# A change to a kernel

A Trainium2 kernel in Tile for eight cores. Each change is traced through the code before it is run; then its result is given, and at the end why.

## The inputs

From the reference program:

~~~python
D_MODEL = 1024
BATCH = 1
SEQ = 1024
DEPTH = 1
D_MIX = D_MODEL
D_POOL = D_MIX // 2
D_CONV = D_MIX - D_POOL
POOL_WINDOWS = (2, 4, 8, 16)
N_POOL_GROUPS = len(POOL_WINDOWS)
POOL_GROUP = D_POOL // N_POOL_GROUPS
CONV_WIDTH = 31
N_CONV_HEADS = 4
CONV_HEAD = D_CONV // N_CONV_HEADS
D_IN = D_POOL + 2 * D_CONV
N_GROUPS = 4
EXPERTS_PER_GROUP = 8
N_EXPERTS = N_GROUPS * EXPERTS_PER_GROUP
TOP_K_FINE = 2
D_EXPERT = D_MODEL // 2
MOE_BLOCK = 128
D_PLE = 256
LN_EPS = 1e-5
DN_ALPHA = (2 * DEPTH) ** 0.25
DN_BETA = (8 * DEPTH) ** -0.25
kernel_name = "hybrid_pool_conv_hmoe_deepnorm"
_drawn_inputs = setup_float32
def setup_float32(seed: int = 0) -> dict:
    key = jax.random.key(0)
    k = jax.random.split(key, 26)
    f32 = jnp.float32
    nrm = lambda kk, shape, s: jax.random.normal(kk, shape, f32) * s
    L = DEPTH
    return {
        "x": nrm(k[0], (BATCH, SEQ, D_MODEL), 1.0),
        "p": nrm(k[1], (DEPTH, BATCH, SEQ, D_PLE), 1.0),
        "w_in": nrm(k[2], (L, D_MODEL, D_IN), D_MODEL ** -0.5),
        "w_pool_mix": nrm(k[3], (L, N_POOL_GROUPS, POOL_GROUP, POOL_GROUP), POOL_GROUP ** -0.5),
        "pool_scale": 1.0 + nrm(k[4], (L, D_POOL), 0.1),
        "w_dw": nrm(k[5], (L, CONV_WIDTH, D_CONV), CONV_WIDTH ** -0.5),
        "b_dw": nrm(k[6], (L, D_CONV), 0.01),
        "conv_ln_g": 1.0 + nrm(k[7], (L, D_CONV), 0.05),
        "conv_ln_b": nrm(k[8], (L, D_CONV), 0.01),
        "w_out": nrm(k[9], (L, D_MIX, D_MODEL), D_MIX ** -0.5 * DN_BETA),
        "ln1_g": 1.0 + nrm(k[10], (L, D_MODEL), 0.05),
        "ln1_b": nrm(k[11], (L, D_MODEL), 0.01),
        "w_coarse": nrm(k[12], (L, D_MODEL, N_GROUPS), D_MODEL ** -0.5),
        "b_coarse": nrm(k[13], (L, N_GROUPS), 0.01),
        "w_fine": nrm(k[14], (L, D_MODEL, N_EXPERTS), D_MODEL ** -0.5),
        "b_fine": nrm(k[15], (L, N_EXPERTS), 0.01),
        "w_gate": nrm(k[16], (L, N_EXPERTS, D_MODEL, D_EXPERT), D_MODEL ** -0.5),
        "w_up": nrm(k[17], (L, N_EXPERTS, D_MODEL, D_EXPERT), D_MODEL ** -0.5),
        "w_down": nrm(k[18], (L, N_EXPERTS, D_EXPERT, D_MODEL), D_EXPERT ** -0.5 * DN_BETA),
        "ln2_g": 1.0 + nrm(k[19], (L, D_MODEL), 0.05),
        "ln2_b": nrm(k[20], (L, D_MODEL), 0.01),
        "w_ple_proj": nrm(k[21], (L, D_PLE, D_MODEL), D_PLE ** -0.5 * DN_BETA),
        "w_ple_gate": nrm(k[22], (L, D_MODEL, D_MODEL), D_MODEL ** -0.5),
        "ln3_g": 1.0 + nrm(k[23], (L, D_MODEL), 0.05),
        "ln3_b": nrm(k[24], (L, D_MODEL), 0.01),
    }
def setup_float32(seed=0):
    import zlib
    import numpy as np
    out = dict(_drawn_inputs(seed))
    spreads = {}
    factors = {'b_dw': 8.0,
     'conv_ln_g': 3.51,
     'conv_ln_b': 23.682,
     'ln1_b': 4.179,
     'b_coarse': 25.034,
     'b_fine': 25.139,
     'ln2_b': 6.087,
     'ln3_b': 5.698}
    for name, (base, spread) in spreads.items():
        noise = np.random.default_rng([zlib.crc32(name.encode()), seed]).standard_normal(out[name].shape)
        drawn = base * np.exp(spread * noise) if base else spread * noise
        out[name] = __import__('jax').numpy.asarray(drawn.astype(out[name].dtype))
    for name, factor in factors.items():
        out[name] = (out[name] * factor).astype(out[name].dtype)
    return out
def setup_inputs():
    return {k: jnp.asarray(v).astype(jnp.bfloat16) for k, v in setup_float32(0).items()}
~~~

## The kernel

This version passes the check below. Parts that the changes do not touch are left out, as marked.

~~~python
import concourse.bass as bass
import concourse.tile as tile
from concourse import mybir
from concourse.libnrt import CoreAddress, logical_to_physical_core_id
from concourse.replica_groups import get_dma_mask_from_physical
BF = mybir.dt.bfloat16
F32 = mybir.dt.float32
I32 = mybir.dt.int32
U32 = mybir.dt.uint32
ACT = mybir.ActivationFunctionType
ALU = mybir.AluOpType
AX = mybir.AxisListType
ALPHA = 2.0 ** 0.25
EPS = 1e-5
NC = 8
T = 128
HALO = 30
XW = T + HALO
BLK = 16
GROUPS = [list(range(8))]
ARMS = 512
def input_shard_spec():
    return {"p": (None, None, ("core_a", "core_b", "hbm"), None)}
def kernel(tc, ins, outs):
# ... lines 25 to 30 left out
    with sb_cm as sb, ps_cm as ps:
        def T_(shape, dt, name, tag=None, bufs=1):
            return sb.tile(shape, dt, name=name, tag=tag or name, bufs=bufs)
        def PA(shape, dt, name):
            return ps.tile(shape, dt, name=name, tag="A", bufs=4)
        def PC(name):
            return ps.tile([128, 512], F32, name=name, tag="C", bufs=4)
        sync_dep = mybir.DependencyInfo(mybir.DependencyClass.Sync, mybir.DependencyReason.DATA)
        chain = []
        def bulk(out, in_, depth=2, after=None):
            i = nc.sync.dma_start(out=out, in_=in_)
            if len(chain) >= depth:
                tc.add_manual_dep(i.ins, chain[-depth].ins.name, sync_dep, reason="bulk load depth")
            if after is not None:
                tc.add_manual_dep(i.ins, after.ins.name, sync_dep, reason="bulk load gate")
            chain.append(i)
            return i
        E = mybir.EngineType
        FIXED = {E.PE, E.DVE, E.Activation, E.Pool, E.SP}
        ms = tc.manual_schedule(engines=FIXED)
        ms.__enter__()
        w_in = ins["w_in"][0]
        win = [T_([128, 8, 512], BF, f"win{j}", tag=f"w3{j}") for j in range(3)]
        def load_win(j, h, eng=None):
            src = w_in[h * 512:(h + 1) * 512, j * 512:(j + 1) * 512].rearrange("(k p) c -> p k c", p=128)
            dst = win[j][:, 4 * h:4 * h + 4]
            if eng is not None:
                eng.dma_start(out=dst, in_=src)
            else:
                nc.sync.dma_start(out=dst, in_=src)
        wdw = T_([31, 512], BF, "wdw", tag="dw")
        nc.scalar.dma_start(out=wdw[:], in_=ins["w_dw"][0])
        load_win(2, 0, nc.scalar)
        pidu = T_([128, 1], U32, "pidu")
        nc.scalar.dma_start(out=pidu[:], in_=nc.partition_id_tensor[0:1, 0:1].partition_broadcast(128))
        RW = 2 * 1024
        rows = T_([1, RW + 512 + 36], BF, "rows", tag="YR")
        nc.scalar.dma_start(out=rows[:, RW:RW + 512], in_=ins["b_dw"][:, :])
        pid = nc.sync.partition_id()
        x_sb = T_([T, 1024], BF, "x_sb", tag="a2")
        xh_sb = T_([HALO, 1024], BF, "xh_sb", tag="b2")
        x2 = ins["x"][0]
        nc.sync.dma_start(out=x_sb[:], in_=x2[bass.ds(pid * T, T), :])
        hoff = (pid + 7) % 8
        nc.sync.dma_start(out=xh_sb[:], in_=x2[bass.ds(hoff * T + (T - HALO), HALO), :])
        load_win(2, 1)
        load_win(1, 0)
        load_win(1, 1)
        vec = T_([12, 128], BF, "vec")
        r = 0
        for nm in ("conv_ln_g", "conv_ln_b", "pool_scale"):
            nc.sync.dma_start(out=vec[r:r + 4, :], in_=ins[nm][0].rearrange("(r c) -> r c", c=128))
            r += 4
        load_win(0, 0)
        load_win(0, 1)
        wpm = T_([128, 4, 128], BF, "wpm")
        nc.sync.dma_start(out=wpm[:], in_=ins["w_pool_mix"][0].rearrange("g c d -> c g d"))
        wout = T_([128, 8, 1024], BF, "wout", tag="RC")
        w_out = ins["w_out"][0].rearrange("(k p) c -> p k c", p=128)
        bulk(wout[:, 0:4], w_out[:, 0:4])
        bulk(wout[:, 4:8], w_out[:, 4:8])
        wg, wu, wd = [], [], []
        def load_expert(le, after=None, part=(0, 1, 2)):
            for j, (lst, nm, k) in enumerate(((wg, "w_gate", 8), (wu, "w_up", 8), (wd, "w_down", 4))):
                if j not in part:
                    continue
                dst = T_([128, k, 4096 // k], BF, f"e{le}{j}", tag=f"w{le}{j}")
                lst.append(dst)
                sv = ins[nm][0][bass.ds(pid + 8 * le, 1)].rearrange("o (k p) c -> p (o k) c", p=128)
                for h in range(2):
                    kk = slice(h * k // 2, (h + 1) * k // 2)
                    bulk(dst[:, kk], sv[:, kk], depth=4, after=after)
        load_expert(0)
        load_expert(1, part=(0, 1))
        vec2 = T_([16, 128], BF, "vec2")
        for i, nm in enumerate(("ln2_g", "ln2_b")):
# ... lines 107 to 121 left out
        def load_small(n):
            for o, i in small[:n]:
                nc.gpsimd.dma_start(out=o, in_=i)
            del small[:n]
        ident = T_([128, 128], BF, "ident")
        g.memset(ident[:], 1.0)
        g.affine_select(out=ident[:], in_=ident[:], pattern=[[-1, 128]], compare_op=ALU.is_equal, fill=0.0, base=0, channel_multiplier=1)
        ones = T_([1, 128], BF, "ones")
# ... lines 130 to 133 left out
        v.tensor_scalar(aI[:, 0], ident[:], ALPHA, None, ALU.mult)
        v.scalar_tensor_tensor(out=aI[:, 1], in0=ident[:], scalar=ALPHA, in1=aI[:, 0], op0=ALU.mult, op1=ALU.subtract)
        mhalf = T_([128, 1], F32, "mhalf")
        v.memset(mhalf[:], -0.5)
        dum = T_([128, 1], F32, "dum")
        s.activation(dum[:], mhalf[:], ACT.Silu)
        def warm(n):
            wz = PA([128, 4, 128], F32, "wz")
            for _ in range(n):
                t.matmul(wz[:], lhsT=ident[:], rhs=ident[:].unsqueeze(1).to_broadcast([128, 4, 128]), start=True, stop=True)
        cum = T_([128, 128], BF, "cum")
        g.memset(cum[:], 1.0)
        g.affine_select(out=cum[:], in_=cum[:], pattern=[[1, 128]], compare_op=ALU.is_gt, fill=0.0, base=0, channel_multiplier=-1)
# ... lines 147 to 150 left out
        invc = T_([128, 4, 128], F32, "invc", tag="sg", bufs=2)
        def rsqrt(dst, var):
            v.tensor_scalar(dst, var, EPS, None, ALU.add)
            g.tensor_tensor(dst, dst, mhalf[:], ALU.pow)
        warm(4)
        wdwT = T_([128, 4, 31], BF, "wdwT")
        pw = PA([128, 4, 32], BF, "pw")
        for m in range(4):
            t.transpose(pw[:, m, 0:31], wdw[:, m * 128:(m + 1) * 128], ident[0:31, 0:31])
        v.tensor_scalar(wdwT[:], pw[:, :, 0:31], 0.5, None, ALU.mult)
        warm(5)
        diag = [T_([128, 31, 128], BF, f"diag{m}", tag=f"RB{m}") for m in range(4)]
        def diag_pool(m, k0, k1):
            g.affine_select(out=diag[m][:, k0:k1], in_=wdwT[:, m, k0:k1].unsqueeze(2).to_broadcast([128, k1 - k0, 128]),
                            pattern=[[0, k1 - k0], [-1, 128]], compare_op=ALU.is_equal, fill=0.0, base=0, channel_multiplier=1)
        def diag_dve(m, k0, k1):
            v.tensor_tensor(diag[m][:, k0:k1], ident[:].unsqueeze(1).to_broadcast([128, k1 - k0, 128]),
                            wdwT[:, m, k0:k1].unsqueeze(2).to_broadcast([128, k1 - k0, 128]), ALU.mult)
# ... lines 169 to 190 left out
        iot = T_([128, 32], F32, "iot")
# ... lines 192 to 202 left out
        def zmm(j):
            pz = [PA([128, XW], F32, f"pz{m}") for m in range(4)]
            for h in range(2):
                for m in range(4):
                    for k in range(4 * h, 4 * h + 4):
                        t.matmul(pz[m][:], lhsT=win[j][:, k, m * 128:(m + 1) * 128], rhs=xT[:, k, :], start=(k == 0), stop=(k == 7))
            return pz
        pm = [PC("pm0"), PC("pm1")]
# ... lines 211 to 224 left out
        rs = T_([128, 4], F32, "rs")
        xh = T_([128, 4, 128], BF, "xh", tag="aT", bufs=2)
        catT = T_([128, 8, 128], BF, "catT", tag="i2")
        vcol = T_([128, 12], F32, "vcol")
        vcol2 = T_([128, 16], F32, "vcol2")
        sa = T_([128, 4, XW], F32, "sa", tag="f2")
        sall = T_([128, 6, XW], F32, "sall", tag="B2")
        s4, s8, s16 = sall[:, 0:3], sall[:, 3:5], sall[:, 5:6]
        pl = T_([128, 4, 128], F32, "pl", tag="sg", bufs=2)
        plb = T_([128, 4, 128], BF, "plb", tag="aT", bufs=2)
        def conv(m):
            pcs[m] = PC("pc")
            for k in range(31):
                t.matmul(pcs[m][:, 0:128], lhsT=uT[:, m, k:k + 128], rhs=diag[m][:, k], start=(k == 0), stop=False)
            t.matmul(pcs[m][:, 0:128], lhsT=ones[:], rhs=rows[:, RW + m * 128:RW + (m + 1) * 128], start=False, stop=True)
        def head_stats(m):
            v.bn_stats(st6[:, m], pcs[m][:, 0:128])
            v.bn_aggr(mv[:, m], st6[:, m])
            rsqrt(rs[:, m:m + 1], mv[:, m, 1:2])
        def head_apply(m):
            v.tensor_scalar(xh[:, m], pcs[m][:, 0:128], mv[:, m, 0:1], rs[:, m:m + 1], ALU.subtract, ALU.mult)
        def head_out(m):
            pt = PA([128, 128], BF, "pt")
            t.transpose(pt[:], xh[:, m], ident[:])
            s.activation(catT[:, 4 + m], pt[:], ACT.Silu, scale=vcol[:, m:m + 1], bias=vcol[:, 4 + m:5 + m])
        def mixmm(k, ns=(0, 1)):
            for n in ns:
                t.matmul(pm[n][:], lhsT=catT[:, k, :], rhs=wout[:, k, n * 512:(n + 1) * 512], start=False, stop=(k == 7))
        conv(0)
        pv = PA([128, 12], BF, "pv")
        t.transpose(pv[:], vec[:], ident[0:12, 0:12])
        v.tensor_copy(vcol[:], pv[:])
        pz = zmm(0)
        for m in range(4):
            s.copy(up[:, m], pz[m][:])
        head_stats(0)
        head_apply(0)
# ... lines 262 to 269 left out
        for i, src in enumerate((sa[:, 0], s4[:, 0], s8[:, 0], s16[:, 0])):
# ... lines 271 to 276 left out
        conv(3)
        pp = PA([128, 4, 128], F32, "pp")
        for i in range(4):
            t.matmul(pp[:, i], lhsT=wpm[:, i], rhs=plb[:, i], start=True, stop=True)
        head_out(2)
        v.tensor_tensor(catT[:, 0:4], pp[:], vcol[:, 8:12].unsqueeze(2).to_broadcast([128, 4, 128]), ALU.mult)
        gpk = T_([128, 8], F32, "gpk")
        g.tensor_copy(gpk[:], gbpk[:, 0])
        wrg = T_([128, 8, 36], F32, "wrg", tag="f2")
        g.tensor_tensor(wrg[:], wr[:], gpk[:].unsqueeze(2).to_broadcast([128, 8, 36]), ALU.mult)
        bbc = T_([128, 8, 128], BF, "bbc", tag="d2")
        g.tensor_copy(bbc[:], gbpk[:, 1].unsqueeze(2).to_broadcast([128, 8, 128]))
        wrh = T_([128, 2, 8, 36], BF, "wrh", tag="dw")
        mixmm(4)
        mixmm(5)
        head_stats(3)
        head_apply(3)
        for k in range(4):
            mixmm(k, (0,))
        mixmm(6, (0,))
        mixmm(0, (1,))
        head_out(3)
        v.tensor_copy(wrh[:, 0], wrg[:])
        v.tensor_tensor(wrh[:, 1], wrg[:], wrh[:, 0], ALU.subtract)
        mixmm(1, (1,))
        mixmm(2, (1,))
        mixmm(7, (0,))
        mixmm(3, (1,))
        mixmm(6, (1,))
        mixmm(7, (1,))
        CW = 256 + 8
        xs0 = T_([128, 2, 8, CW], BF, "xs0", tag="RB0")
        xs1 = T_([128, 8, 512], BF, "xs1", tag="RB1")
        xr0 = T_([128, 2, 8, CW], BF, "xr0", tag="RB2")
        xr1 = T_([128, 8, 512], BF, "xr1", tag="RB3")
        g.memset(xs0[:, :, :, 256:], 0.0)
        cc_cm = tc.collective(replica_groups=GROUPS, shared_outs=[xr0[:], xr1[:]], sems=3, stream="d")
        cc = cc_cm.__enter__()
        pbr = PA([128, 36], F32, "pbr")
        for k in range(8):
            t.matmul(pbr[:], lhsT=bbc[:, k], rhs=wr[:, k], start=(k == 0), stop=False)
        t.matmul(pbr[:], lhsT=ones[:], rhs=rows[:, RW + 512:RW + 548], start=False, stop=True)
        gb01 = T_([128, 2, 1024], BF, "gb01", tag="V")
        gb = [gb01[:, 0], gb01[:, 1]] + [T_([128, 1024], BF, f"gb{i}")[:] for i in range(2, 6)]
        def gbcast(i, n):
            pb = PA([128, 512], F32, "pb")
            t.matmul(pb[:], lhsT=ones[:], rhs=rows[:, i * 1024 + n * 512:i * 1024 + (n + 1) * 512], start=True, stop=True)
            s.copy(gb[i][:, n * 512:(n + 1) * 512], pb[:])
        for n in range(2):
            for i in range(2):
                gbcast(i, n)
        warm(4)
        def ln_stats(src, tagp):
            st = T_([128, 2, 6], F32, tagp + "st")
            mv1 = T_([128, 2], F32, tagp + "mv")
            for n in range(2):
                v.bn_stats(st[:, n], src[n][:])
            return finish_stats(st, mv1, tagp)
        def finish_stats(st, mv1, tagp):
            v.bn_aggr(mv1[:], st[:])
            r1 = T_([128, 2], F32, tagp + "rs")
            rsqrt(r1[:, 0:1], mv1[:, 1:2])
            v.tensor_scalar(r1[:, 1:2], mv1[:, 0:1], r1[:, 0:1], -1.0, ALU.mult, ALU.mult)
            return mv1, r1
        def ln_apply(dst, src, mv1, r1):
            v.tensor_scalar(dst[:, 0:512], src[0][:], mv1[:, 0:1], r1[:, 0:1], ALU.subtract, ALU.mult)
            s.activation(dst[:, 512:1024], src[1][:], ACT.Identity, scale=r1[:, 0:1], bias=r1[:, 1:2])
        mv1, r1 = ln_stats(pm, "l1")
        xb = T_([128, 1024], BF, "xb", tag="i2")
        ln_apply(xb, pm, mv1, r1)
        hb = []
        for n in range(2):
            sl = slice(n * 512, (n + 1) * 512)
            ht = T_([128, 512], F32, "ht", tag="sg", bufs=2)
            hb.append(T_([128, 512], BF, f"hb{n}", tag=("ut", "dw")[n]))
            g.tensor_mul(ht[:], xb[:, sl], gb01[:, 0, sl])
            g.tensor_add(hb[n][:], ht[:], gb01[:, 1, sl])
        rbias = T_([128, 36], F32, "rbias")
        v.tensor_copy(rbias[:], pbr[:])
        ph = [PA([128, 4, 128], BF, "ph") for _ in range(2)]
        for k in range(8):
            t.transpose(ph[k // 4][:, k % 4], xb[:, k::8], ident[:])
        warm(1)
        hT = T_([128, 8, 128], BF, "hT", tag="d2")
        v.tensor_copy(hT[:, 0:4], ph[0][:])
        s.copy(hT[:, 4:8], ph[1][:])
        pr = PA([128, 36], F32, "pr")
        for k in range(8):
            for q in range(2):
                t.matmul(pr[:], lhsT=hT[:, k], rhs=wrh[:, q, k], start=(q == 0 and k == 0), stop=(q == 1 and k == 7))
        warm(3)
        L = T_([128, 36], F32, "L")
        v.tensor_add(L[:], pr[:], rbias[:])
        cm = T_([128, 2], F32, "cm")
        v.tensor_reduce(cm[:, 0:1], L[:, 0:4], AX.X, ALU.max)
        ng = T_([128, 4], F32, "ng")
        v.tensor_scalar(ng[:], L[:, 0:4], cm[:, 0:1], -1e30, ALU.is_lt, ALU.mult)
# ... lines 374 to 379 left out
        v.tensor_scalar(mask[:], fmf, m8[:, 1:2], None, ALU.is_ge)
        pp_ = PA([128, 32], F32, "ppos")
        t.matmul(pp_[:], lhsT=cum[:], rhs=mask[:], start=True, stop=True)
        pcnt = PA([128, 32], F32, "pcnt")
        t.matmul(pcnt[:], lhsT=allones[:], rhs=mask[:], start=True, stop=True)
        warm(1)
        oh = T_([128, 2, 2, 8, 2, BLK], BF, "oh", tag="e2")
        posv = pp_[:].rearrange("p (h l S) -> p h S l", S=8, h=2)
        def onehot(eng, src, b, h):
            eng.tensor_tensor(oh[:, b, h], src[:, h].unsqueeze(3).to_broadcast([128, 8, 2, BLK]),
                            iot[:, b * BLK:(b + 1) * BLK].unsqueeze(1).unsqueeze(1).to_broadcast([128, 8, 2, BLK]), ALU.is_equal)
        ys = T_([128, 8, 1024], BF, "ys", tag="RC")
        yr = T_([128, 8, 1024], BF, "yr", tag="YR")
        onehot(v, posv, 0, 0)
        onehot(v, posv, 0, 1)
        s.copy(xs0[:, 0, :, 256:260], pcnt[:].rearrange("p (l S) -> p S l", S=8))
        pos = T_([128, 32], F32, "pos")
        s.copy(pos[:], pp_[:])
        poss = pos[:].rearrange("p (h l S) -> p h S l", S=8, h=2)
        def send(i, xs_, xr_):
            return cc.remote_dma_broadcast_einops(xr_, xs_, remote_sem=cc.sems[i], rearrange="R P S F -> S P R F")
        for h in range(2):
            for k2 in range(4):
                pd = PA([128, 2, 8, 32], F32, "pd")
                for j in range(2):
                    k = 2 * k2 + j
                    t.matmul(pd[:, j], lhsT=hb[k // 4][:, (k % 4) * 128:(k % 4 + 1) * 128], rhs=oh[:, 0, h].rearrange("p S l a -> p (S l a)"), start=True, stop=True)
                (v.tensor_copy if k2 % 2 else s.copy)(xs0[:, h, :, k2 * 64:(k2 + 1) * 64].rearrange("p S (k c) -> p k S c", k=2), pd[:])
            inc = send(h, xs0[:, h], xr0[:, h])
            if h == 0:
                load_expert(1, cc.last_trigger, part=(2,))
        for h in range(2):
            cc.wait_inc(cc.sems[h], inc, acquire=[xr0[:, h]])
        load_expert(2, cc.last_trigger)
        def gateup(b, le):
            def rhs(k):
                if b == 0:
                    c = k * 32 + (le % 2) * BLK
                    return xr0[:, le // 2, :, c:c + BLK]
                c = k * 64 + le * BLK
                return xr1[:, :, c:c + BLK]
            return ffn_in(wg[le], wu[le], rhs)
        def ffn_in(wg_, wu_, rhs):
            pg = PA([128, 4, 128], F32, "pg")
            pu = PA([128, 4, 128], F32, "pu")
            for dst, w in ((pg, wg_), (pu, wu_)):
                for m in range(4):
                    for k in range(8):
                        t.matmul(dst[:, m], lhsT=w[:, k, m * 128:(m + 1) * 128], rhs=rhs(k), start=(k == 0), stop=(k == 7))
            sg = sb.tile([128, 512], F32, name="sg", tag="sg", bufs=2)
            s.activation(sg[:], pg[:].rearrange("p m c -> p (m c)"), ACT.Silu)
            aT = sb.tile([128, 4, 128], BF, name="aT", tag="aT", bufs=2)
            v.tensor_mul(aT[:].rearrange("p m c -> p (m c)"), sg[:], pu[:].rearrange("p m c -> p (m c)"))
            return aT
        def down(b, le, aT):
            u = b * 4 + le
            for n in range(2):
                py = PC("py")
                for k in range(4):
                    t.matmul(py[:], lhsT=aT[:, k], rhs=wd[le][:, k, n * 512:(n + 1) * 512], start=(k == 0), stop=(k == 3))
                if n == 0:
                    v.tensor_copy(ys[:, u, 0:512], py[:])
                else:
                    s.copy(ys[:, u, 512:1024], py[:])
        def ysend(u, sem=None, sl=slice(0, 1024)):
            return cc.remote_dma_broadcast_einops(yr[u * BLK:(u + 1) * BLK, :, sl], ys[:, u, sl], remote_sem=cc.sems[u if sem is None else sem],
                                                  rearrange="R (S a) d -> S a R d", sizes={"S": 8, "a": BLK})
        def second(le):
            with tc.If((flags // (2 ** le)) % 2 > 0):
                down(1, le, gateup(1, le))
        onehot(v, poss, 1, 0)
        onehot(v, poss, 1, 1)
        SLOTS = 2 * BLK
        key = T_([1, 32], F32, "key", tag="tg")
        v.scalar_tensor_tensor(out=key[:], in0=pcnt[0:1, :], scalar=32.0, in1=iot[0:1, :], op0=ALU.mult, op1=ALU.add)
        v.tensor_scalar(key[:], key[:], 256.0, None, ALU.add)
        key8 = T_([1, 8], F32, "key8")
        v.max(key8[:], key[:])
        keyi = T_([1, 8], I32, "keyi")
        v.tensor_copy(keyi[:], key8[:])
        v.tensor_scalar(key8[:], key8[:], float((SLOTS + 1) * 32), None, ALU.is_ge)
        v.tensor_reduce(key[:, 0:1], key8[:], AX.X, ALU.add)
        warm(7)
        aT = gateup(0, 0)
        for k in range(8):
            pd = PA([128, 2, 8, 32], F32, "pd")
            t.matmul(pd[:], lhsT=hb[k // 4][:, (k % 4) * 128:(k % 4 + 1) * 128], rhs=oh[:, 1].rearrange("p h S l a -> p (h S l a)"), start=True, stop=True)
            (v.tensor_copy if k % 2 else s.copy)(xs1[:, :, k * 64:(k + 1) * 64].rearrange("p S (h c) -> p h S c", h=2), pd[:])
        inc = send(2, xs1[:], xr1[:])
        cc.wait_inc(cc.sems[2], inc, acquire=[xr1[:]])
        cc_cm.__exit__(None, None, None)
        load_expert(3)
        cmx = T_([1, 4], F32, "cmx")
        v.tensor_reduce(cmx[:], xr0[0:1, 0, :, 256:260].rearrange("p R l -> p l R"), AX.X, ALU.max)
        v.tensor_scalar(cmx[:, 0:4], cmx[:, 0:4], float(BLK), None, ALU.is_gt)
        for l in range(1, 4):
            v.scalar_tensor_tensor(out=cmx[:, 0:1], in0=cmx[:, l:l + 1], scalar=float(2 ** l), in1=cmx[:, 0:1], op0=ALU.mult, op1=ALU.add)
        cmi = T_([1, 1], I32, "cmi")
        v.scalar_tensor_tensor(out=cmx[:, 0:1], in0=key[:, 0:1], scalar=16.0, in1=cmx[:, 0:1], op0=ALU.mult, op1=ALU.add)
# ... lines 479 to 488 left out
        wm = T_([128, 32], F32, "wm")
        v.scalar_tensor_tensor(out=wm[:], in0=dd[:, 0, 4:36], scalar=1.0, in1=mask[:], op0=ALU.mult, op1=ALU.mult, accum_out=sc[:, 1:2])
        v.tensor_mul(sc[:, 2:3], sc[:, 0:1], sc[:, 1:2])
        v.reciprocal(sc[:, 3:4], sc[:, 2:3])
        v.tensor_scalar(wm[:], wm[:], sc[:, 3:4], None, ALU.mult)
        ovw = T_([128, 32], F32, "ovw")
        v.scalar_tensor_tensor(out=ovw[:], in0=pos[:], scalar=float(SLOTS - 256), in1=wm[:], op0=ALU.is_ge, op1=ALU.mult)
        ohw = T_([128, 8, 2, 2, 2, BLK], BF, "ohw", tag="a2")
        wmv = wm[:].rearrange("p (h l S) -> p h S l", S=8, h=2)
        for b in range(2):
            for h in range(2):
                g.tensor_tensor(ohw[:, :, b, h], oh[:, b, h], wmv[:, h].unsqueeze(3).to_broadcast([128, 8, 2, BLK]), ALU.mult)
        r1a = T_([128, 2], F32, "r1a")
        v.tensor_scalar(r1a[:], r1[:], ALPHA, None, ALU.mult)
        v1 = [T_([128, 512], F32, "v10", tag="c2"), T_([128, 512], F32, "v11", tag="f2")]
        for n in range(2):
# ... lines 505 to 507 left out
        g.memset(ys[:, 4:8], 0.0)
        for n in range(2):
            g.tensor_mul(v1[n][:], v1[n][:], gb01[:, 0, n * 512:(n + 1) * 512])
        a1 = gateup(0, 1)
        for n in range(2):
            sl = slice(n * 512, (n + 1) * 512)
            v.scalar_tensor_tensor(out=v1[n][:], in0=gb01[:, 1, sl], scalar=ALPHA, in1=v1[n][:], op0=ALU.mult, op1=ALU.add)
            s.copy(bhl[:, 0, sl], v1[n][:])
            g.tensor_sub(bhl[:, 1, sl], v1[n][:], bhl[:, 0, sl])
        ALL = (E.PE, E.DVE, E.Activation, E.Pool, E.SP)
        flags = nc.values_load(cmi[0:1, 0:1], engines=ALL, min_val=0, max_val=143)
        down(0, 0, aT)
        cc_cm = tc.collective(replica_groups=GROUPS, shared_outs=[yr[:]], sems=9, stream="y")
        cc = cc_cm.__enter__()
        ysend(0)
        pwt = PA([128, 8, 128], BF, "pwt")
        for R in range(8):
            t.transpose(pwt[:, R], ohw[:, R].rearrange("p b h l a -> p (b h l a)"), ident[:])
        v.tensor_copy(WcT[:], pwt[:])
        a2 = gateup(0, 2)
        down(0, 1, a1)
        ysend(1)
        second(0)
# ... lines 531 to 546 left out
        inc = ysend(7)
# ... lines 548 to 551 left out
        for n in range(2):
            for q in range(2):
                t.matmul(pco[n][:], lhsT=ident[:], rhs=bhl[:, q, n * 512:(n + 1) * 512], start=(q == 0), stop=False)
        down(0, 3, a3)
        ysend(3, 3, slice(0, 512))
        ysend(3, 8, slice(512, 1024))
        pT = T_([128, 2, 128], BF, "pT", tag="i2")
        ppt = PA([128, 2, 128], BF, "ppt")
        for k in range(2):
            t.transpose(ppt[:, k], pt_sb[:, k * 128:(k + 1) * 128], ident[:])
        v.tensor_scalar(pT[:], ppt[:], 0.5, None, ALU.mult)
        hTf = T_([128, 8, 128], BF, "hTf", tag="d2")
        fw = [T_([128, k, 4096 // k], BF, f"fw{j}", tag=f"w2{j}") for j, k in enumerate((8, 8, 4))]
# ... lines 565 to 567 left out
        with tc.If(nov > 0) as tail:
            for q in range(2):
                pf = PA([128, 4, 128], BF, "pf")
                for k in range(4):
                    t.transpose(pf[:, k], hb[q][:, k * 128:(k + 1) * 128], ident[:])
                v.tensor_copy(hTf[:, 4 * q:4 * q + 4], pf[:])
            with tc.For_i(0, nov) as it:
                kv = nc.values_load(keyi[0:1, bass.ds(it, 1)], engines=(E.DVE, E.Pool), min_val=0, max_val=128 * 32 + 31)
                e = kv % 32
                for j, nm in enumerate(("w_gate", "w_up", "w_down")):
                    nc.gpsimd.dma_start(out=fw[j][:], in_=ins[nm][0][bass.ds(e, 1)].rearrange("o (k p) c -> p (o k) c", p=128))
                v.tensor_scalar(dgo[:], ident[:], ovw[:, bass.ds(e, 1)], None, ALU.mult)
# ... lines 580 to 590 left out
        for i, nm in enumerate(("ln2_g", "ln2_b", "ln3_g", "ln3_b")):
            bulk(gb[i + 2], ins[nm][0].partition_broadcast(128), depth=4, after=cc.last_trigger)
        for u in (0, 1, 2, 4, 5, 6, 7):
            cc.wait_inc(cc.sems[u], inc, acquire=[yr[:]])
        cc.wait_inc(cc.sems[3], inc, acquire=[yr[:, :, 0:512]])
        cc.wait_inc(cc.sems[8], inc, acquire=[yr[:, :, 512:1024]])
        cc_cm.__exit__(None, None, None)
        oab = [T_([128, 8, 512], BF, f"oa{n}", tag=f"RB{2 + n}") for n in range(2)]
        oa = [oab[0][:, :, 0:256], oab[0][:, :, 256:512], oab[1][:]]
        cc_cm = tc.collective(replica_groups=GROUPS, shared_outs=[oab[0][:], oab[1][:]], sems=3, stream="o")
        cc = cc_cm.__enter__()
# ... lines 602 to 615 left out
        ND = 5
# ... lines 617 to 663 left out
        CUT = (0, 256, 512, 1024)
        SL = [slice(CUT[n], CUT[n + 1]) for n in range(3)]
        for sl in SL:
            v.scalar_tensor_tensor(out=ob[:, sl], in0=x3[:, sl], scalar=r3[:, 0:1], in1=gb[5][:, sl], op0=ALU.mult, op1=ALU.add)
        for arm in tc.SwitchCoreId(engines=(E.Pool,), n=ARMS):
# ... lines 669 to 674 left out
            if rank == 0:
                cc.wait_entry_barrier(synchronizes=[])
                inc = sum(get_dma_mask_from_physical(logical_to_physical_core_id(first + r, node), to).bit_count() for r in range(1, NC))
                for n in range(3):
                    cc.wait_inc(cc.sems[n], inc, acquire=[oa[n]])
                continue
            for n in range(3):
# ... lines 682 to 692 left out
~~~

## The check

Each version is built for the chip and then run in the instruction-level simulator with its race detector on. The run must end, and the outputs must be finite and agree with the reference within bounds. A version can fail by a data race, a semaphore race, a deadlock, NaN or inf, wrong values, a read of memory that it has not written, or a refusal by the build. The simulator fills memory that was never written with NaN and refuses most reads of bytes that still belong to an earlier tile. Tile gives a tile its slot at its first write; tiles of one tag take their slots in the order in which the code first writes them, while other ready work may be reordered; a deadlock over slots is found when the kernel is built.

## Change 1, to the kernel above

~~~diff
--- before.py
+++ after.py
@@ -60,7 +60,8 @@
                 nc.sync.dma_start(out=dst, in_=src)
         wdw = T_([31, 512], BF, "wdw", tag="dw")
         nc.scalar.dma_start(out=wdw[:], in_=ins["w_dw"][0])
-        load_win(2, 0, nc.scalar)
+        wq = w_in[0:512, 1024:1536].rearrange("(k p) c -> p k c", p=128)
+        nc.scalar.dma_start(out=win[2][:, 0:2], in_=wq[:, 0:2])
         pidu = T_([128, 1], U32, "pidu")
         nc.scalar.dma_start(out=pidu[:], in_=nc.partition_id_tensor[0:1, 0:1].partition_broadcast(128))
         RW = 2 * 1024
@@ -73,14 +74,18 @@
         nc.sync.dma_start(out=x_sb[:], in_=x2[bass.ds(pid * T, T), :])
         hoff = (pid + 7) % 8
         nc.sync.dma_start(out=xh_sb[:], in_=x2[bass.ds(hoff * T + (T - HALO), HALO), :])
+        nc.sync.dma_start(out=win[2][:, 2:4], in_=wq[:, 2:4])
         load_win(2, 1)
         load_win(1, 0)
         load_win(1, 1)
-        vec = T_([12, 128], BF, "vec")
+        vec = T_([28, 128], BF, "vec")
         r = 0
         for nm in ("conv_ln_g", "conv_ln_b", "pool_scale"):
             nc.sync.dma_start(out=vec[r:r + 4, :], in_=ins[nm][0].rearrange("(r c) -> r c", c=128))
             r += 4
+        for nm in ("ln1_g", "ln1_b"):
+            nc.sync.dma_start(out=vec[r:r + 8, :], in_=ins[nm][0].rearrange("(r c) -> r c", c=128))
+            r += 8
         load_win(0, 0)
         load_win(0, 1)
         wpm = T_([128, 4, 128], BF, "wpm")
@@ -137,10 +142,10 @@
         v.memset(mhalf[:], -0.5)
         dum = T_([128, 1], F32, "dum")
         s.activation(dum[:], mhalf[:], ACT.Silu)
-        def warm(n):
-            wz = PA([128, 4, 128], F32, "wz")
+        def warm(n, c=False):
+            wz = PC("wz")[:].rearrange("p (q c) -> p q c", q=4) if c else PA([128, 4, 128], F32, "wz")[:]
             for _ in range(n):
-                t.matmul(wz[:], lhsT=ident[:], rhs=ident[:].unsqueeze(1).to_broadcast([128, 4, 128]), start=True, stop=True)
+                t.matmul(wz, lhsT=ident[:], rhs=ident[:].unsqueeze(1).to_broadcast([128, 4, 128]), start=True, stop=True)
         cum = T_([128, 128], BF, "cum")
         g.memset(cum[:], 1.0)
         g.affine_select(out=cum[:], in_=cum[:], pattern=[[1, 128]], compare_op=ALU.is_gt, fill=0.0, base=0, channel_multiplier=-1)
@@ -158,7 +163,7 @@
         for m in range(4):
             t.transpose(pw[:, m, 0:31], wdw[:, m * 128:(m + 1) * 128], ident[0:31, 0:31])
         v.tensor_scalar(wdwT[:], pw[:, :, 0:31], 0.5, None, ALU.mult)
-        warm(5)
+        warm(3)
         diag = [T_([128, 31, 128], BF, f"diag{m}", tag=f"RB{m}") for m in range(4)]
         def diag_pool(m, k0, k1):
             g.affine_select(out=diag[m][:, k0:k1], in_=wdwT[:, m, k0:k1].unsqueeze(2).to_broadcast([128, k1 - k0, 128]),
@@ -225,7 +230,7 @@
         rs = T_([128, 4], F32, "rs")
         xh = T_([128, 4, 128], BF, "xh", tag="aT", bufs=2)
         catT = T_([128, 8, 128], BF, "catT", tag="i2")
-        vcol = T_([128, 12], F32, "vcol")
+        vcol = T_([128, 28], F32, "vcol")
         vcol2 = T_([128, 16], F32, "vcol2")
         sa = T_([128, 4, XW], F32, "sa", tag="f2")
         sall = T_([128, 6, XW], F32, "sall", tag="B2")
@@ -251,8 +256,8 @@
             for n in ns:
                 t.matmul(pm[n][:], lhsT=catT[:, k, :], rhs=wout[:, k, n * 512:(n + 1) * 512], start=False, stop=(k == 7))
         conv(0)
-        pv = PA([128, 12], BF, "pv")
-        t.transpose(pv[:], vec[:], ident[0:12, 0:12])
+        pv = PA([128, 28], BF, "pv")
+        t.transpose(pv[:], vec[:], ident[0:28, 0:28])
         v.tensor_copy(vcol[:], pv[:])
         pz = zmm(0)
         for m in range(4):
@@ -278,7 +283,19 @@
         pp = PA([128, 4, 128], F32, "pp")
         for i in range(4):
             t.matmul(pp[:, i], lhsT=wpm[:, i], rhs=plb[:, i], start=True, stop=True)
+        gb01 = T_([128, 2, 1024], BF, "gb01", tag="V")
+        gb = [gb01[:, 0], gb01[:, 1]] + [T_([128, 1024], BF, f"gb{i}")[:] for i in range(2, 6)]
+        def gbcast(i, n, move=True):
+            pb = PA([128, 512], F32, "pb")
+            t.matmul(pb[:], lhsT=ones[:], rhs=rows[:, i * 1024 + n * 512:i * 1024 + (n + 1) * 512], start=True, stop=True)
+            if move:
+                s.copy(gb[i][:, n * 512:(n + 1) * 512], pb[:])
+            return pb
+        mixmm(4)
+        mixmm(5)
         head_out(2)
+        gbcast(0, 0)
+        gbcast(1, 0)
         v.tensor_tensor(catT[:, 0:4], pp[:], vcol[:, 8:12].unsqueeze(2).to_broadcast([128, 4, 128]), ALU.mult)
         gpk = T_([128, 8], F32, "gpk")
         g.tensor_copy(gpk[:], gbpk[:, 0])
@@ -287,8 +304,6 @@
         bbc = T_([128, 8, 128], BF, "bbc", tag="d2")
         g.tensor_copy(bbc[:], gbpk[:, 1].unsqueeze(2).to_broadcast([128, 8, 128]))
         wrh = T_([128, 2, 8, 36], BF, "wrh", tag="dw")
-        mixmm(4)
-        mixmm(5)
         head_stats(3)
         head_apply(3)
         for k in range(4):
@@ -304,27 +319,25 @@
         mixmm(3, (1,))
         mixmm(6, (1,))
         mixmm(7, (1,))
-        CW = 256 + 8
-        xs0 = T_([128, 2, 8, CW], BF, "xs0", tag="RB0")
+        C0 = 8 * BLK
+        C1 = 8 * 3 * BLK + 8
+        xs0 = T_([128, 8 * (C0 + C1)], BF, "xs0", tag="RB0")
         xs1 = T_([128, 8, 512], BF, "xs1", tag="RB1")
-        xr0 = T_([128, 2, 8, CW], BF, "xr0", tag="RB2")
+        xr0 = T_([128, 8 * (C0 + C1)], BF, "xr0", tag="RB2")
         xr1 = T_([128, 8, 512], BF, "xr1", tag="RB3")
-        g.memset(xs0[:, :, :, 256:], 0.0)
+        xsa, xra = [q[:, 0:8 * C0].rearrange("p (S c) -> p S c", S=8) for q in (xs0, xr0)]
+        xsb, xrb = [q[:, 8 * C0:].rearrange("p (S c) -> p S c", S=8) for q in (xs0, xr0)]
+        g.memset(xsb[:, :, C1 - 8:], 0.0)
         cc_cm = tc.collective(replica_groups=GROUPS, shared_outs=[xr0[:], xr1[:]], sems=3, stream="d")
         cc = cc_cm.__enter__()
         pbr = PA([128, 36], F32, "pbr")
         for k in range(8):
             t.matmul(pbr[:], lhsT=bbc[:, k], rhs=wr[:, k], start=(k == 0), stop=False)
         t.matmul(pbr[:], lhsT=ones[:], rhs=rows[:, RW + 512:RW + 548], start=False, stop=True)
-        gb01 = T_([128, 2, 1024], BF, "gb01", tag="V")
-        gb = [gb01[:, 0], gb01[:, 1]] + [T_([128, 1024], BF, f"gb{i}")[:] for i in range(2, 6)]
-        def gbcast(i, n):
-            pb = PA([128, 512], F32, "pb")
-            t.matmul(pb[:], lhsT=ones[:], rhs=rows[:, i * 1024 + n * 512:i * 1024 + (n + 1) * 512], start=True, stop=True)
-            s.copy(gb[i][:, n * 512:(n + 1) * 512], pb[:])
-        for n in range(2):
-            for i in range(2):
-                gbcast(i, n)
+        rbias = T_([128, 36], F32, "rbias")
+        s.copy(rbias[:], pbr[:])
+        gbcast(0, 1)
+        pb_last = gbcast(1, 1, False)
         warm(4)
         def ln_stats(src, tagp):
             st = T_([128, 2, 6], F32, tagp + "st")
@@ -341,32 +354,38 @@
         def ln_apply(dst, src, mv1, r1):
             v.tensor_scalar(dst[:, 0:512], src[0][:], mv1[:, 0:1], r1[:, 0:1], ALU.subtract, ALU.mult)
             s.activation(dst[:, 512:1024], src[1][:], ACT.Identity, scale=r1[:, 0:1], bias=r1[:, 1:2])
-        mv1, r1 = ln_stats(pm, "l1")
+        st1 = T_([128, 2, 6], F32, "l1st")
+        mv1 = T_([128, 2], F32, "l1mv")
+        for n in range(2):
+            v.bn_stats(st1[:, n], pm[n][:])
+        v.bn_aggr(mv1[:], st1[:])
+        nm1 = T_([128, 1], F32, "nm1")
+        v.tensor_scalar(nm1[:], mv1[:, 0:1], -1.0, None, ALU.mult)
+        xc = [T_([128, 512], BF, "xc0", tag="ut"), T_([128, 512], BF, "xc1", tag="aT", bufs=2)]
+        v.tensor_scalar(xc[0][:], pm[0][:], mv1[:, 0:1], None, ALU.subtract)
+        s.activation(xc[1][:], pm[1][:], ACT.Identity, bias=nm1[:, 0:1])
+        s.copy(gb[1][:, 512:], pb_last[:])
+        r1 = T_([128, 2], F32, "l1rs")
+        rsqrt(r1[:, 0:1], mv1[:, 1:2])
+        v.tensor_scalar(r1[:, 1:2], mv1[:, 0:1], r1[:, 0:1], -1.0, ALU.mult, ALU.mult)
         xb = T_([128, 1024], BF, "xb", tag="i2")
-        ln_apply(xb, pm, mv1, r1)
-        hb = []
-        for n in range(2):
-            sl = slice(n * 512, (n + 1) * 512)
-            ht = T_([128, 512], F32, "ht", tag="sg", bufs=2)
-            hb.append(T_([128, 512], BF, f"hb{n}", tag=("ut", "dw")[n]))
-            g.tensor_mul(ht[:], xb[:, sl], gb01[:, 0, sl])
-            g.tensor_add(hb[n][:], ht[:], gb01[:, 1, sl])
-        rbias = T_([128, 36], F32, "rbias")
-        v.tensor_copy(rbias[:], pbr[:])
         ph = [PA([128, 4, 128], BF, "ph") for _ in range(2)]
         for k in range(8):
-            t.transpose(ph[k // 4][:, k % 4], xb[:, k::8], ident[:])
+            for j in range(2):
+                t.transpose(ph[k // 4][64 * j:64 * j + 64, k % 4], xc[j][:, k::8], ident[:])
         warm(1)
         hT = T_([128, 8, 128], BF, "hT", tag="d2")
         v.tensor_copy(hT[:, 0:4], ph[0][:])
         s.copy(hT[:, 4:8], ph[1][:])
+        for n in range(2):
+            s.activation(xb[:, n * 512:(n + 1) * 512], pm[n][:], ACT.Identity, scale=r1[:, 0:1], bias=r1[:, 1:2])
         pr = PA([128, 36], F32, "pr")
         for k in range(8):
             for q in range(2):
                 t.matmul(pr[:], lhsT=hT[:, k], rhs=wrh[:, q, k], start=(q == 0 and k == 0), stop=(q == 1 and k == 7))
         warm(3)
         L = T_([128, 36], F32, "L")
-        v.tensor_add(L[:], pr[:], rbias[:])
+        v.scalar_tensor_tensor(out=L[:], in0=pr[:], scalar=r1[:, 0:1], in1=rbias[:], op0=ALU.mult, op1=ALU.add)
         cm = T_([128, 2], F32, "cm")
         v.tensor_reduce(cm[:, 0:1], L[:, 0:4], AX.X, ALU.max)
         ng = T_([128, 4], F32, "ng")
@@ -383,49 +402,61 @@
         pcnt = PA([128, 32], F32, "pcnt")
         t.matmul(pcnt[:], lhsT=allones[:], rhs=mask[:], start=True, stop=True)
         warm(1)
-        oh = T_([128, 2, 2, 8, 2, BLK], BF, "oh", tag="e2")
-        posv = pp_[:].rearrange("p (h l S) -> p h S l", S=8, h=2)
-        def onehot(eng, src, b, h):
-            eng.tensor_tensor(oh[:, b, h], src[:, h].unsqueeze(3).to_broadcast([128, 8, 2, BLK]),
-                            iot[:, b * BLK:(b + 1) * BLK].unsqueeze(1).unsqueeze(1).to_broadcast([128, 8, 2, BLK]), ALU.is_equal)
+        oh = T_([128, 2, 8, 4, BLK], BF, "oh", tag="e2")
+        def onehot(src, b, l0, l1):
+            v.tensor_tensor(oh[:, b, :, l0:l1], src[:, :, l0:l1].unsqueeze(3).to_broadcast([128, 8, l1 - l0, BLK]),
+                            iot[:, b * BLK:(b + 1) * BLK].unsqueeze(1).unsqueeze(1).to_broadcast([128, 8, l1 - l0, BLK]), ALU.is_equal)
         ys = T_([128, 8, 1024], BF, "ys", tag="RC")
         yr = T_([128, 8, 1024], BF, "yr", tag="YR")
-        onehot(v, posv, 0, 0)
-        onehot(v, posv, 0, 1)
-        s.copy(xs0[:, 0, :, 256:260], pcnt[:].rearrange("p (l S) -> p S l", S=8))
+        posv = pp_[:].rearrange("p (l S) -> p S l", S=8)
+        onehot(posv, 0, 0, 1)
+        onehot(posv, 0, 1, 4)
         pos = T_([128, 32], F32, "pos")
-        s.copy(pos[:], pp_[:])
-        poss = pos[:].rearrange("p (h l S) -> p h S l", S=8, h=2)
+        poss = pos[:].rearrange("p (l S) -> p S l", S=8)
         def send(i, xs_, xr_):
             return cc.remote_dma_broadcast_einops(xr_, xs_, remote_sem=cc.sems[i], rearrange="R P S F -> S P R F")
-        for h in range(2):
-            for k2 in range(4):
-                pd = PA([128, 2, 8, 32], F32, "pd")
-                for j in range(2):
-                    k = 2 * k2 + j
-                    t.matmul(pd[:, j], lhsT=hb[k // 4][:, (k % 4) * 128:(k % 4 + 1) * 128], rhs=oh[:, 0, h].rearrange("p S l a -> p (S l a)"), start=True, stop=True)
-                (v.tensor_copy if k2 % 2 else s.copy)(xs0[:, h, :, k2 * 64:(k2 + 1) * 64].rearrange("p S (k c) -> p k S c", k=2), pd[:])
-            inc = send(h, xs0[:, h], xr0[:, h])
-            if h == 0:
-                load_expert(1, cc.last_trigger, part=(2,))
-        for h in range(2):
-            cc.wait_inc(cc.sems[h], inc, acquire=[xr0[:, h]])
-        load_expert(2, cc.last_trigger)
-        def gateup(b, le):
+        def h_out(on_v, out, in_, k):
+            if on_v:
+                v.tensor_scalar(out, in_, vcol[:, 12 + k:13 + k], vcol[:, 20 + k:21 + k], ALU.mult, ALU.add)
+            else:
+                s.activation(out, in_, ACT.Identity, scale=vcol[:, 12 + k:13 + k], bias=vcol[:, 20 + k:21 + k])
+        pda = [PA([128, 4, 8, BLK], F32, "pda") for _ in range(2)]
+        for k in (0, 4, 1, 5, 2, 6, 3, 7):
+            t.matmul(pda[k // 4][:, k % 4], lhsT=xb[:, k * 128:(k + 1) * 128], rhs=oh[:, 0, :, 0], start=True, stop=True)
+        for k in (0, 4, 1, 5, 2, 6, 3, 7):
+            h_out(k < 4, xsa[:, :, k * BLK:(k + 1) * BLK], pda[k // 4][:, k % 4], k)
+        inc = send(0, xsa, xra)
+        cc.wait_inc(cc.sems[0], inc, acquire=[xra])
+        load_expert(1, cc.last_trigger, part=(2,))
+        load_expert(2, cc.last_trigger, part=(0,))
+        s.copy(pos[:], pp_[:])
+        s.copy(xsb[:, :, C1 - 8:C1 - 4], pcnt[:].rearrange("p (l S) -> p S l", S=8))
+        def fill_rest(ks):
+            for k in ks:
+                pd = PA([128, 8, 3 * BLK], F32, "pd")
+                t.matmul(pd[:], lhsT=xb[:, k * 128:(k + 1) * 128], rhs=oh[:, 0, :, 1:4].rearrange("p S l a -> p S (l a)"), start=True, stop=True)
+                h_out(k % 2 == 0, xsb[:, :, k * 3 * BLK:(k + 1) * 3 * BLK], pd[:], k)
+        warm(6, True)
+        fill_rest(range(4))
+        def gateup(b, le, between=None):
             def rhs(k):
+                if b == 0 and le == 0:
+                    return xra[:, :, k * BLK:(k + 1) * BLK]
                 if b == 0:
-                    c = k * 32 + (le % 2) * BLK
-                    return xr0[:, le // 2, :, c:c + BLK]
+                    c = k * 3 * BLK + (le - 1) * BLK
+                    return xrb[:, :, c:c + BLK]
                 c = k * 64 + le * BLK
                 return xr1[:, :, c:c + BLK]
-            return ffn_in(wg[le], wu[le], rhs)
-        def ffn_in(wg_, wu_, rhs):
+            return ffn_in(wg[le], wu[le], rhs, between)
+        def ffn_in(wg_, wu_, rhs, between=None):
             pg = PA([128, 4, 128], F32, "pg")
-            pu = PA([128, 4, 128], F32, "pu")
-            for dst, w in ((pg, wg_), (pu, wu_)):
+            for j, w in enumerate((wg_, wu_)):
+                dst = pu = PA([128, 4, 128], F32, "pu") if j else pg
                 for m in range(4):
                     for k in range(8):
                         t.matmul(dst[:, m], lhsT=w[:, k, m * 128:(m + 1) * 128], rhs=rhs(k), start=(k == 0), stop=(k == 7))
+                    if between:
+                        between.pop(0)()
             sg = sb.tile([128, 512], F32, name="sg", tag="sg", bufs=2)
             s.activation(sg[:], pg[:].rearrange("p m c -> p (m c)"), ACT.Silu)
             aT = sb.tile([128, 4, 128], BF, name="aT", tag="aT", bufs=2)
@@ -447,8 +478,7 @@
         def second(le):
             with tc.If((flags // (2 ** le)) % 2 > 0):
                 down(1, le, gateup(1, le))
-        onehot(v, poss, 1, 0)
-        onehot(v, poss, 1, 1)
+        onehot(poss, 1, 0, 4)
         SLOTS = 2 * BLK
         key = T_([1, 32], F32, "key", tag="tg")
         v.scalar_tensor_tensor(out=key[:], in0=pcnt[0:1, :], scalar=32.0, in1=iot[0:1, :], op0=ALU.mult, op1=ALU.add)
@@ -459,18 +489,29 @@
         v.tensor_copy(keyi[:], key8[:])
         v.tensor_scalar(key8[:], key8[:], float((SLOTS + 1) * 32), None, ALU.is_ge)
         v.tensor_reduce(key[:, 0:1], key8[:], AX.X, ALU.add)
-        warm(7)
-        aT = gateup(0, 0)
-        for k in range(8):
-            pd = PA([128, 2, 8, 32], F32, "pd")
-            t.matmul(pd[:], lhsT=hb[k // 4][:, (k % 4) * 128:(k % 4 + 1) * 128], rhs=oh[:, 1].rearrange("p h S l a -> p (h S l a)"), start=True, stop=True)
-            (v.tensor_copy if k % 2 else s.copy)(xs1[:, :, k * 64:(k + 1) * 64].rearrange("p S (h c) -> p h S c", h=2), pd[:])
+        def send_rest():
+            inc = send(1, xsb, xrb)
+            cc.wait_inc(cc.sems[1], inc, acquire=[xrb])
+            load_expert(2, cc.last_trigger, part=(1, 2))
+        def fill_b1(k):
+            pd = PA([128, 8, 4 * BLK], F32, "pd")
+            t.matmul(pd[:], lhsT=xb[:, k * 128:(k + 1) * 128], rhs=oh[:, 1].rearrange("p S l a -> p S (l a)"), start=True, stop=True)
+            h_out(k % 2 == 1, xs1[:, :, k * 64:(k + 1) * 64], pd[:], k)
+        fills = [lambda k=k: fill_rest((k,)) for k in range(4, 8)]
+        fills += [lambda k=k: fill_b1(k) for k in range(8)]
+        fills.insert(5, send_rest)
+        warm(1)
+        f1 = fills[8:]
+        aT = gateup(0, 0, fills[:8])
+        for f in f1[:1]:
+            f()
+        a1 = gateup(0, 1, f1[1:])
         inc = send(2, xs1[:], xr1[:])
         cc.wait_inc(cc.sems[2], inc, acquire=[xr1[:]])
         cc_cm.__exit__(None, None, None)
         load_expert(3)
         cmx = T_([1, 4], F32, "cmx")
-        v.tensor_reduce(cmx[:], xr0[0:1, 0, :, 256:260].rearrange("p R l -> p l R"), AX.X, ALU.max)
+        v.tensor_reduce(cmx[:], xrb[0:1, :, C1 - 8:C1 - 4].rearrange("p R l -> p l R"), AX.X, ALU.max)
         v.tensor_scalar(cmx[:, 0:4], cmx[:, 0:4], float(BLK), None, ALU.is_gt)
         for l in range(1, 4):
             v.scalar_tensor_tensor(out=cmx[:, 0:1], in0=cmx[:, l:l + 1], scalar=float(2 ** l), in1=cmx[:, 0:1], op0=ALU.mult, op1=ALU.add)
@@ -493,11 +534,10 @@
         v.tensor_scalar(wm[:], wm[:], sc[:, 3:4], None, ALU.mult)
         ovw = T_([128, 32], F32, "ovw")
         v.scalar_tensor_tensor(out=ovw[:], in0=pos[:], scalar=float(SLOTS - 256), in1=wm[:], op0=ALU.is_ge, op1=ALU.mult)
-        ohw = T_([128, 8, 2, 2, 2, BLK], BF, "ohw", tag="a2")
-        wmv = wm[:].rearrange("p (h l S) -> p h S l", S=8, h=2)
+        ohw = T_([128, 8, 2, 4, BLK], BF, "ohw", tag="a2")
+        wmv = wm[:].rearrange("p (l S) -> p S l", S=8)
         for b in range(2):
-            for h in range(2):
-                g.tensor_tensor(ohw[:, :, b, h], oh[:, b, h], wmv[:, h].unsqueeze(3).to_broadcast([128, 8, 2, BLK]), ALU.mult)
+            g.tensor_tensor(ohw[:, :, b], oh[:, b], wmv.unsqueeze(3).to_broadcast([128, 8, 4, BLK]), ALU.mult)
         r1a = T_([128, 2], F32, "r1a")
         v.tensor_scalar(r1a[:], r1[:], ALPHA, None, ALU.mult)
         v1 = [T_([128, 512], F32, "v10", tag="c2"), T_([128, 512], F32, "v11", tag="f2")]
@@ -508,7 +548,6 @@
         g.memset(ys[:, 4:8], 0.0)
         for n in range(2):
             g.tensor_mul(v1[n][:], v1[n][:], gb01[:, 0, n * 512:(n + 1) * 512])
-        a1 = gateup(0, 1)
         for n in range(2):
             sl = slice(n * 512, (n + 1) * 512)
             v.scalar_tensor_tensor(out=v1[n][:], in0=gb01[:, 1, sl], scalar=ALPHA, in1=v1[n][:], op0=ALU.mult, op1=ALU.add)
@@ -522,7 +561,7 @@
         ysend(0)
         pwt = PA([128, 8, 128], BF, "pwt")
         for R in range(8):
-            t.transpose(pwt[:, R], ohw[:, R].rearrange("p b h l a -> p (b h l a)"), ident[:])
+            t.transpose(pwt[:, R], ohw[:, R].rearrange("p b l a -> p (b l a)"), ident[:])
         v.tensor_copy(WcT[:], pwt[:])
         a2 = gateup(0, 2)
         down(0, 1, a1)
@@ -555,7 +594,7 @@
         down(0, 3, a3)
         ysend(3, 3, slice(0, 512))
         ysend(3, 8, slice(512, 1024))
-        pT = T_([128, 2, 128], BF, "pT", tag="i2")
+        pT = T_([128, 2, 128], BF, "pT", tag="ut")
         ppt = PA([128, 2, 128], BF, "ppt")
         for k in range(2):
             t.transpose(ppt[:, k], pt_sb[:, k * 128:(k + 1) * 128], ident[:])
@@ -569,8 +608,9 @@
             for q in range(2):
                 pf = PA([128, 4, 128], BF, "pf")
                 for k in range(4):
-                    t.transpose(pf[:, k], hb[q][:, k * 128:(k + 1) * 128], ident[:])
-                v.tensor_copy(hTf[:, 4 * q:4 * q + 4], pf[:])
+                    t.transpose(pf[:, k], xb[:, (4 * q + k) * 128:(4 * q + k + 1) * 128], ident[:])
+                for k in range(4):
+                    h_out(True, hTf[:, 4 * q + k], pf[:, k], 4 * q + k)
             with tc.For_i(0, nov) as it:
                 kv = nc.values_load(keyi[0:1, bass.ds(it, 1)], engines=(E.DVE, E.Pool), min_val=0, max_val=128 * 32 + 31)
                 e = kv % 32
~~~

### Trace

1. Hunks in order.
- `load_win(2, 0)` is split: chunks 0:2 on the scalar queue, 2:4 on sync.
- `vec` and `vcol` grow from 12 to 28 for ln1 g and b.
- `warm` may use tag C.
- `gbcast` moves up, as do `mixmm(4)` and `mixmm(5)`.
- `xs0`/`xr0` become flat, with parts a (8x128) and b (8x392).
- The router takes `xc` (tags `ut`, `aT`) without rsqrt, scaling afterwards.
- `hb` goes; `xb` is dispatched and g, b are applied in `h_out`.
- `oh`/`ohw` use a single l axis.
- Sends become a, b, xs1 on sems 0, 1, 2, with fills interleaved in `gateup`.
- `pT` moves to `ut`; the tail reads `xb`.

2. Weights. The old `load_win(2, 0)` wrote `win[2][:, 0:4]` from rows 0:512, columns 1024:1536. `wq` names the same region, and 0:2 plus 2:4 cover it.

3. vec. Rows 0-11 are as before; ln1_g fills 12-19 and ln1_b fills 20-27, each [8,128]. The transpose with `ident[0:28, 0:28]` gives [128,28], an even count of bf16. Then `vcol[p, 12+k]` = ln1_g[128k+p] and column 20+k is b. `h_out` writes feature 128k+p on partition p, because `lhsT=xb[:, k*128:(k+1)*128]`. Columns match.

4. Early `gbcast`: are `rows[:, 0:2048]` written by then? The loader is in left-out lines. Every line from `conv(3)` to the old `gbcast` is printed and none loads `rows`, so the load precedes `conv(3)`. No earlier holder of tag `V` is printed; no reader printed after `conv(3)` names that tag. That point stays unseen.

5. `mixmm(4)`, `mixmm(5)` before `head_out(2)`. They read `catT[:, 4]` and `[:, 5]`, from head_out(0) and (1). Nothing printed between `conv(3)` and the old place writes those, so both writes came earlier. pm[0] then runs 4, 5, 0-3, 6, 7 and pm[1] runs 4, 5, 0-3, 6, 7; k=7 with stop stays last in each.

6. PSUM tag A, four slots, front part. pp, pt, pb, pb fill four. pt of `head_out(3)` needs one: the ACT copies of both pb come before its activation, and pp is read on DVE before `head_stats(3)`. Next pbr (freed by the `rbias` copy), pb, pb_last, wz. ph, ph and the next wz follow while pb_last is held until `s.copy(gb[1][:, 512:], pb_last[:])`, which sits behind only `xc[1]` on ACT. `xc[1]` needs `nm1` and pm, not ph. No cycle.

7. Router. Half j, column 8i+k is global 512j+8i+k, landing on row 64j+i of `ph[k // 4][64 * j:64 * j + 64, k % 4]`; the old `xb[:, k::8]` put the same column on row 64j+i. Output starts at partition 0 or 64, a legal column tile for 64 columns, and each row is 128 bf16, an even count on aligned words. A bf16 transpose clears written bits but not data, so the two halves do not erase each other. The two column tiles write disjoint partitions of one bank; the Trainium skill's PSUM page allows that for column tiles. `L = pr * r1 + rbias` equals the old logits, since r1 is per token and bias is outside it. Rounding is of the same relative size as before.

8. Tags. `ut`: uT (by `conv`), `xc0`, then `pT`; `xc0` is last read by the transposes. `aT`: xh and plb, both finished by `head_out(3)` and pp, then `xc1`, then aT and a1. With `xc1` gone, two slots hold aT and a1, and a2 comes after `down(0, 0, aT)`. `i2`: catT then xb, and xb can hold the slot to the tail without blocking `pT` because `pT` left `i2`. `dw`: wdw, wrh. Space: RB0 and RB2 shrink from 8448 to 8320 B, while vcol adds 64 B; growth is nil.

9. One-hot. Expert e = l*8+S; the old (h l S) gives (2h+l)*8+S, the same with le = 2h+l. `ohw[:, R]` flattens b, l, a to 128 rows, u = 4b+l, matching `ys` units. pda is [128,4,8,16] F32 = 2048 B, one bank per four k; each matmul starts and stops on its own slice, so clearing bits harms no open group.

10. Buffers sent. xsa: k*16 for k = 0..7 covers 128 columns. xsb: k*48 covers 384; the memset covers 384:392 and the `pcnt` copy 384:388. xs1: k*64 covers 512. Nothing unwritten is sent. Receiver: `c = k * 3 * BLK + (le - 1) * BLK`, at k=7, le=3: 336+32+16 = 384, inside the filled part. `cmx` reads 384:388.

11. Do empty slots matter? They now hold b, not 0, since `h_out` adds it. The FFN result is finite and `ohw` is zero there, so its weight is zero.

12. Interleaving. `fills` has 4+8 entries plus `send_rest` at index 5: r4 r5 r6 r7 b0 send b1 b2 | b3..b7. The first `gateup` pops exactly eight; b3 runs alone; `gateup(0, 1)` gets four and then `if between` is false. `send_rest` follows r7, and its wait precedes the reads of xrb by `gateup(0, 1)`. `wd` order: part 2 of expert 1 is appended before expert 2's; `wg[2]` comes before expert 3's.

13. Slots A there: pp_, pcnt, pda, pda is four, wz having no reader. Fill pds take slots after the h_outs on both engines. pp_ is freed by the `pos` copy, pcnt by the key line, ahead of later h_outs on DVE. pu is first written in the second pass, after r4-r7; pg, pu and two rotating pds fit. The sg activation comes after b2's h_out in order. `warm(6, True)` uses C, where at most pm0 and pm1 may be held by left-out reads; two more slots exist.

14. Semaphores. Each of sems 0, 1, 2 gets one send and one wait with that send's inc. Every core issues send 0 before wait 0 and send 1 before wait 1, so no cross-core cycle. `pos` is viewed early but written by `s.copy(pos[:], pp_[:])` before `onehot(poss, 1, 0, 4)`.

15. Tail. `pf` blocks 4q+k of xb pass through `h_out` with the same index into hTf; h is restored for all tokens.

16. No fault is found. The riskiest access is the early `gb01` write into tag `V`, whose former holder, if any, is unprinted; the riskiest traced one is `gateup(0, 1)` reading xrb, closed by `cc.wait_inc(cc.sems[1], inc, acquire=[xrb])`. The forecast is a pass.

Verdict before the run: it passes the check (chance of passing: 78 in 100).

### Result

The version passed the check.

## Why change 1 passed

A near version deadlocked:

~~~text
concourse.bass_interp.DeadlockException: Deadlock detected!
Tile pT_1678 (needed by I-1682, InstTensorScalarPtr from kernel.py::583) is waiting for a slot of tag 'i2' of pool 'sb' (bufs=1); all of that tag's slots are held by xb_660.
If the tiles on a line above must be live at the same time, raise bufs= for their tag or give some of them another tag.
Core 0, ins I-1693, InstRegisterAlu from kernel.py::589 deadlocked waiting for instruction I-1682, InstTensorScalarPtr from kernel.py::583 to start in instruction I-1693
Core 0, ins I-1689, BassTileConditionalBlock from kernel.py::589 deadlocked waiting for instruction I-1693, InstRegisterAlu from kernel.py::589 to start in instruction I-1689
[cut]
~~~

From that version to this one (the hunks that bear on the fault; 9 others are left out):

~~~diff
--- before.py
+++ after.py
@@ -577,5 +595,5 @@
         ysend(3, 3, slice(0, 512))
         ysend(3, 8, slice(512, 1024))
-        pT = T_([128, 2, 128], BF, "pT", tag="i2")
+        pT = T_([128, 2, 128], BF, "pT", tag="ut")
         ppt = PA([128, 2, 128], BF, "ppt")
         for k in range(2):
~~~

The place that could most easily have broken is the lifetime of `xb`, which holds tag `i2` with one slot. The change removes `hb` and makes the tail read `xb` itself: `t.transpose(pf[:, k], xb[:, (4 * q + k) * 128:(4 * q + k + 1) * 128], ident[:])` inside `with tc.If(nov > 0) as tail:`. `pT` is first written before that block, by `v.tensor_scalar(pT[:], ppt[:], 0.5, None, ALU.mult)`. If `pT` shared `i2`, its write would need the slot that `xb` gives up only after the later tail.

The near version kept `tag="i2"` on `pT`. Its message says this directly: `pT_1678`, needed by I-1682, waits for tag `i2`, held by `xb_660`. I-1693 and the conditional block I-1689 (likely the tail) wait behind I-1682. The rule, that a tile waits until its tag has a free slot, comes from the message.

The line that keeps it right is `pT = T_([128, 2, 128], BF, "pT", tag="ut")`. There the holder is `xc0`, whose printed readers are the router transposes, long before `pT`.

The original kernel also had `pT` on `i2`; it was safe because its tail read `hb[q]`, on `ut` and `dw`. A slot deadlock found while building leaves no program for a chip.

The trace in hindsight. The forecast was right. Step 8 decided it by noting that `pT` left `i2`: the near version's message shows `pT` waiting for that tag's slot while `xb` holds it. Step 16 did not carry it through, naming `gb01` and the `xrb` read as riskiest.

Step 6, "sits behind only `xc[1]` on ACT", is false: `s.copy(rbias[:], pbr[:])` and the copy of `gbcast(0, 1)` also stand ahead there. They need no `ph` tile, so the conclusion stands.

Step 4 (whether `V` had an earlier holder), step 8 (`uT` on `ut`) and step 13 (who still holds tag C) rested on left-out lines. The pass settles that none of these blocks this version in the simulator.

To carry over. When a change gives a tile a later reader, here `xb` read in the tail in place of `hb`, check every tile of the same one-slot tag whose first write comes before that reader.
